# A change to a kernel

A Trainium2 kernel in raw Bass. Each change is traced through the code before it is run; then its result is given, and at the end why.

## The inputs

From the reference program:

~~~python
D_MODEL = 1024
BATCH = 1
SEQ = 512
DEPTH = 1
D_CONV = D_MODEL // 2
CONV_WIDTH = 31
M_INNER = D_MODEL // 2
M_HEADS = 4
M_HEAD_DIM = M_INNER // M_HEADS
QK_CONV_WIDTH = 4
CHUNK = 64
N_GROUPS = 4
E_PER_GROUP = 8
N_EXPERTS = N_GROUPS * E_PER_GROUP
TOP_K = 2
D_EXPERT = D_MODEL // 2
EXPERT_ROWS = 128
RMS_EPS = 1e-6
LN_EPS = 1e-5
IN_WIDTHS = (D_CONV, D_CONV, M_INNER, M_INNER, M_INNER, M_INNER, M_HEADS, M_HEADS, D_MODEL, D_MODEL)
D_IN = 2 * D_CONV + 4 * M_INNER + 2 * M_HEADS + 2 * D_MODEL
DEPTH_2 = 2
N_A_LAYERS = DEPTH_2 // 2
N_B_LAYERS = DEPTH_2 - N_A_LAYERS
A_HEADS = 8
A_DK = 128
A_DV = 128
A_CONV = 4
A_CHUNK = 64
A_QK = A_HEADS * A_DK
A_V = A_HEADS * A_DV
A_IN = 2 * A_QK + 2 * A_V + 2 * A_HEADS
B_HEADS = 16
B_KV_HEADS = 4
B_GROUP = B_HEADS // B_KV_HEADS
B_DH = 64
B_WINDOW = 128
B_BLOCK = 128
FFN_DIM = 2816
FFN_CONV = 3
EPS = 1e-6
_drawn_inputs = setup_inputs
def setup_inputs(seed=0):
    out = dict(first_inputs(seed))
    for name, value in second_inputs(seed + 1).items():
        if name != "x":
            out[name + "_2"] = value
    return out
def setup_inputs(seed=0):
    import zlib
    import numpy as np
    out = dict(_drawn_inputs(seed))
    spreads = {}
    factors = {'g_norm1': 6.671,
     'conv_dw_b': 5.256,
     'conv_ln_g': 8.0,
     'conv_ln_b': 6.669,
     'qk_conv_b': 7.338,
     'm_norm_g': 8.0,
     'g_norm2': 3.239,
     'b_rg': 8.0,
     'b_re': 8.0,
     'kv_norm_2': 3.631,
     'kv_b_2': 3.668,
     'b_norm_2': 6.147,
     'b_b_q_2': 8.0,
     'b_b_o_2': 9.834,
     'f_conv_b_2': 2.992,
     'b_sinks_2': 7.7}
    for name, (base, spread) in spreads.items():
        noise = np.random.default_rng([zlib.crc32(name.encode()), seed]).standard_normal(out[name].shape)
        drawn = base * np.exp(spread * noise) if base else spread * noise
        out[name] = __import__('jax').numpy.asarray(drawn.astype(out[name].dtype))
    for name, factor in factors.items():
        out[name] = (out[name] * factor).astype(out[name].dtype)
    return out
~~~

## The kernel

This version passes the check below. Parts that the changes do not touch are left out, as marked.

~~~python
from contextlib import ExitStack
import numpy as np
import concourse.bass as bass
from concourse import mybir
ALU = mybir.AluOpType
ACT = mybir.ActivationFunctionType
AX = mybir.AxisListType.X
F32 = mybir.dt.float32
F32R = mybir.dt.float32r
I32 = mybir.dt.int32
P = 128
D = 1024
T = 512
KD = D // P
NT = T // P
# ... lines 16 to 25 left out
DH = 8
# ... lines 27 to 30 left out
FT = FF // P
# ... lines 32 to 55 left out
UNITS = UNITS1 + UNITS2
NU1, NU = len(UNITS1), len(UNITS)
UIDX = {n: i for i, n in enumerate(UNITS)}
# ... lines 59 to 64 left out
G_CONV, G_MOUT, G_WOUT, G_AIN, G_AOUT, G_UP0, G_DN0, G_KV, G_WQ, G_WO, G_UP1, G_DN1 = 10, 12, 14, 16, 24, 26, 37, 39, 40, 42, 44, 55
TILE_DONE, UNIT_USED, EMPTIED = [], {}, []
# ... lines 67 to 87 left out
def build(nc, xt_in, wada, wall, wexp, w_if, w_router, w_ab, vecs, rows, b_if, cst_in, ints, att_bias, out_t):
# ... lines 89 to 92 left out
    with ctx:
        def sb(name, shape, dt=F32):
            return ctx.enter_context(nc.sbuf_tensor(name, shape, dt))
        sems = {}
        def S(name):
            if name not in sems:
                sems[name] = ctx.enter_context(nc.semaphore(name))
            return sems[name]
        PS = ctx.enter_context(nc.psum_tensor("PS", [P, 8, 512], F32))
        with ExitStack() as views:
            def view(name, *dims):
                return views.enter_context(nc.sbuf_tensor(name, [P, *dims], F32R))
            h_r = view("h_r", KD, T)
            ring_r = view("ring_r", 2, 8, 512)
            hid_r = view("hid_r", FT, 512)
# ... lines 108 to 113 left out
        ring = sb("ring", [P, 2, 8, 512])
        A = sb("A", [P, 59, 512])
        x = sb("x", [P, KD, T])
        sq = sb("sq", [P, 2, T])
        rstd = sb("rstd", [P, T])
# ... lines 119 to 121 left out
        eps = sb("eps", [P, 4])
# ... lines 123 to 125 left out
        def V(name, i=0, n=1):
            return vec[:, VOFF[name] + i:VOFF[name] + i + n]
# ... lines 128 to 133 left out
        ident, ones = C("ident"), C("ones")
# ... lines 135 to 163 left out
        posi = sb("posi", [P, 2, NT], I32)
        rstdT = sb("rstdT", [P, NT])
        wab = sb("wab", [P, KD, 2 * DH])
        ab = sb("ab", [P, NT, 2 * DH])
        dl = [sb(f"dl{i}", [P, NT, DH]) for i in range(6)]
        glast = sb("glast", [P, DH])
        ab_rows = A[0:2 * DH, 57, :]
        wab_hi, wab_lo = [top_r[:, 12, 256 * i:256 * i + KD * 2 * DH].rearrange("p (a b) -> p a b", b=2 * DH) for i in range(2)]
        sm = [sb(f"sm{i}", [P, 2, 8]) for i in range(4)]
# ... lines 173 to 191 stand in the diff
        hid = [A[:, 40 + j, :] for j in range(2)]
        yb = [A[:, 44 + 2 * j:46 + 2 * j, :] for j in range(2)]
        PAIRS_MIN = 2 * T // T * (T // P) // 2
        PAIRS_MAX = NB // 2
        def a_r(u, n=1):
            for first, size, v in ((0, FT, hid_r), (22, 8, hb_hi_r), (30, 8, w_hi_r), (38, 8, h_hi_r), (46, 13, top_r)):
# ... lines 198 to 204 left out
        def m_weights(p):
            j, part, k = piece(p)
            w = 8 * (3 * j + part - 2)
            lo = ring_r[:, part, k:k + 2, :] if w < 0 else a_r(w + k, 2)
# ... lines 209 to 220 left out
        def freed(eng, g):
            if g >= 0:
                e, n = EMPTIED[g]
                eng.wait_ge(S({"A": "ev_act", "D": "ev_dve", "X": "xt"}[e]), n)
# ... lines 225 to 244 left out
        def _(sp):
# ... lines 246 to 262 left out
            for u in range(2):
                sp.dma_start(ring[:, u], wall[u]).then_inc(S(f"unit{u}"), 16)
            for a in range(4, 8):
                load_ada(a)
            for u in range(2, NU1):
# ... lines 268 to 271 left out
                sp.dma_start(ring[:, u % 2], wall[u]).then_inc(S(f"unit{u % 2}"), 16)
# ... lines 273 to 296 left out
            for u in range(NU1, NU1 + 2):
                sp.dma_start(ring[:, u % 2], wall[u]).then_inc(S(f"unit{u % 2}"), 16)
            sp.dma_start(wab[:], w_ab).then_inc(S("small3"), 16)
            def load(u):
                sp.wait_ge(S("mm"), UNIT_USED[UNITS[u - 2]])
                sp.dma_start(ring[:, u % 2], wall[u]).then_inc(S(f"unit{u % 2}"), 16)
            def load_up(layer):
                u0 = UIDX[f"up{layer}_0"]
                load(u0)
                load(u0 + 1)
                with sp.Fori(0, (FU - 3) // 2) as i:
                    for j in range(2):
                        sp.wait_ge(S("mm"), 8 * i + UNIT_USED[UNITS[u0 + j]])
                        sp.dma_start(ring[:, (u0 + j) % 2], wall[bass.ds(2 * i + u0 + 2 + j, 1)].rearrange("a p k n -> p (a k) n")).then_inc(S(f"unit{(u0 + j) % 2}"), 16)
# ... lines 311 to 317 stand in the diff
                load(u)
            sp.wait_ge(S("xt"), 40)
            sp.dma_start(A[:, 12:20, :], att_bias.rearrange("p a b -> p (a b)").rearrange("p (a b) -> p a b", b=512)).then_inc(S("bias"), 16)
            for u in range(UIDX["w_q1"] + 1, UIDX["up1_0"]):
                load(u)
            load_up(1)
            for u in range(UIDX["down1_0"], NU):
# ... lines 325 to 329 left out
        def _(pe):
# ... lines 331 to 342 left out
            def norm(n, bank):
                for k in range(KD):
                    pe.wait_ge(S("sq"), KD * n + k + 1)
                    mm(PS[:, bank, :], ones, sq[:, k % 2, :], start=k == 0, stop=k == KD - 1).then_inc(S("sq_used"), 1)
# ... lines 347 to 359 left out
            def wait_split(n):
                pe.wait_ge(S("h_lo"), KD * (n + 1))
# ... lines 362 to 468 left out
            with pe.Fori(0, n) as i:
                for p in range(PIECES):
# ... lines 471 to 480 left out
                    _, lo, hi = m_weights(p)
                    for q in range(2):
                        k = k0 + q
                        if part < 2:
                            out, cols = PS[:, 2 + 2 * j + part, :], slice((k % 4) * P, (k % 4 + 1) * P)
                            x_hi, x_lo = xT_hi[j][:, k // 4, cols], xT_lo[j][:, k // 4, cols]
                            first, final = k == 0, k == KD - 1
                        else:
                            out, cols = PS[:, (6 if j == 0 else 4) + k // 4, :], slice((k % 4) * P, (k % 4 + 1) * P)
# ... lines 490 to 505 left out
            for k in range(KD):
                for t in range(NT):
                    last = nc.tensor.transpose(PS[:, k, t * P:(t + 1) * P], A[:, 16 + 2 * t + k // 4, (k % 4) * P:(k % 4 + 1) * P], ident)
                last.then_inc(S("yT"), 1)
            norm(2, 0)
            def w_split(slot, k, cols):
                return w_hi_r[:, k, cols], ring_r[:, slot, k, cols]
            def h_split(k):
# ... lines 514 to 520 stand in the diff
                    pe.wait_ge(S("w_lo"), split_count(UIDX[name], j))
                    if g == G_AIN + 1 and j == 3:
# ... lines 523 to 533 stand in the diff
                pe.wait_ge(S("w_lo"), split_count(UIDX[name], 0))
                for k in range(KD):
                    pe.wait_ge(S("h_lo"), KD * split + k + 1)
                    last = product(PS[:, 4 * (g % 2), :], w_split(unit_slot(name), k, slice(0, P)), h_split(k), k == 0, k == KD - 1)
# ... lines 538 to 540 left out
            def other_tiles(g, tiles):
                name = GROUPS[g][0][0]
                for j in tiles:
                    pe.wait_ge(S("w_lo"), split_count(UIDX[name], j))
                    for k in range(KD):
                        last = product(PS[:, 4 * (g % 2) + j, :], w_split(unit_slot(name), k, slice(j * P, (j + 1) * P)), h_split(k), k == 0, k == KD - 1)
# ... lines 547 to 549 left out
            for k in range(KD):
                last = product(PS[0:2 * DH, 4, :], (wab_hi[:, k, :], wab_lo[:, k, :]), h_split(k), k == 0, k == KD - 1)
            last.then_inc(S("ab_mm"), 1)
            sgroup(G_AIN, h_split)
            pe.wait_ge(S("ab_ev"), 1)
            for t in range(NT):
# ... lines 556 to 570 stand in the diff
            last.then_inc(S("gc_mm"), 1)
            for t in range(NT):
                for which in range(2):
                    if which == 0:
                        pe.wait_ge(S("a_silu"), 24)
                        if t == 1:
                            pe.wait_ge(S("gc"), 1)
                        if t >= 2:
                            pe.wait_ge(S("vt"), t - 1)
                    else:
                        pe.wait_ge(S("l_n"), 16)
                        if t >= 2:
                            pe.wait_ge(S("kt"), t - 1)
# ... lines 584 to 591 left out
            def row_sums(c):
                heads(6 * (c % 2), lambda hd: dl[1][:, c, hd:hd + 1].broadcast_to([P, P]), lambda hd: C("tri_incl")).then_inc(S("d_gc"), 1)
            pe.wait_ge(S("vt"), NT)
            pe.wait_ge(S("kt"), NT)
            row_sums(0)
            row_sums(1)
            for c in range(NT):
                cols = slice(c * P, (c + 1) * P)
                if c:
                    pe.wait_ge(S("d_ua"), 2 * c - 1)
                heads(2, lambda hd: A[:, 8 + hd, cols], lambda hd: A[:, 8 + hd, cols]).then_inc(S("d_kk"), 1)
                if c:
                    pe.wait_ge(S("d_ua"), 2 * c)
                heads(4, lambda hd: A[:, 8 + hd, cols], lambda hd: A[:, hd, cols]).then_inc(S("d_kk"), 1)
                if c + 2 < NT:
# ... lines 607 to 621 stand in the diff
                for hd in range(DH):
# ... lines 623 to 653 stand in the diff
                        for hd in range(4 * s, 4 * s + 4):
                            out = PS[:, 4 + s, (hd % 4) * P:(hd % 4 + 1) * P]
# ... lines 656 to 681 stand in the diff
                other_tiles(g_up, range(1, 4))
                pe.wait_ge(S("std"), n + 1)
                sgroup(g_up + 1, h_split)
                with pe.Fori(0, (FU - 3) // 2) as i:
                    for j in range(2):
                        pe.wait_ge(S("ev_dve"), 8 * i + EMPTIED[g_up + j][1])
                        for t in range(4):
                            pe.wait_ge(S("w_lo"), 8 * i + split_count(u0 + 2 + j, t))
# ... lines 690 to 693 left out
                for m in range(2):
                    g = g_dn + m
                    freed(pe, g - 2)
                    for ui in range(3):
                        u = UIDX[f"down{layer}_{3 * m + ui}"]
                        nk = 8 if ui < 2 else FT - 16
                        for j in range(4):
                            pe.wait_ge(S("w_lo"), split_count(u, j))
# ... lines 702 to 713 left out
            pe.wait_ge(S("w_lo"), split_count(UIDX["kv"], 3))
# ... lines 715 to 720 left out
            pe.wait_ge(S("std"), 6)
# ... lines 722 to 766 left out
        def _(act):
            a_ = nc.scalar.activation
            chain = [0]
            def link(ins):
                chain[0] += 1
                ins.then_inc(S("act"), 1)
                act.wait_ge(S("act"), chain[0])
# ... lines 774 to 776 left out
            def norm(n):
# ... lines 778 to 786 left out
                bank = NORM_BANK[n]
# ... lines 788 to 835 left out
            for hd in range(MH):
# ... lines 837 to 839 left out
                for s in range(NT):
                    bias = gT[:, s, hd:hd + 1]
# ... lines 842 to 868 left out
            def rows_hi(j, count):
                act.wait_ge(S("m_tr"), count)
                a_(xT_hi[j], PS[:, 0:2, :], ACT.Copy).then_inc(S("m_xh"), 1)
            def hidden_hi_T(j, i):
                act.wait_ge(S("m_tr"), m_turn(i, 2 + j))
                a_(hT_hi[j], PS[:, 0, :], ACT.Copy).then_inc(S("m_xh"), 1)
            def y_out(j, used, scattered):
                act.wait_ge(S("m_pc"), used)
                rwait(act, S(f"sc{j}"), scattered)
                a_(yb[j], PS[:, 6 - 2 * j:8 - 2 * j, :], ACT.Copy).then_inc(S(f"m_y{j}"), 1)
# ... lines 879 to 882 left out
            with act.Fori(0, n) as i:
                for p in range(PIECES):
# ... lines 885 to 889 left out
                    a_(hi, w, ACT.Copy).then_inc(S("m_hi"), 1)
# ... lines 891 to 905 left out
            a_(yb[1], PS[:, 4:6, :], ACT.Copy).then_inc(S("m_y1"), 1)
            norm(2)
            def w_hi(u, j, load_count=None, free_count=None, slot=None):
                slot = u % 2 if slot is None else slot
                act.wait_ge(S(f"unit{slot}"), 16 * (u // 2 + 1) if load_count is None else load_count)
                if free_count is not None or u > NU1:
                    act.wait_ge(S("mm"), tile_done(u - 1, j) if free_count is None else free_count)
                a_(w_hi_r[:, :, j * P:(j + 1) * P], ring[:, slot, :, j * P:(j + 1) * P], ACT.Copy).then_inc(S("w_hi"), 1)
            def h_hi(ready, count, src=None, dst=None):
                for k in range(KD):
                    act.wait_ge(S(ready), count - KD + k + 1)
                    a_((h_hi_r if dst is None else dst)[:, k, :], h[:, k, :] if src is None else A[:, src + k, :], ACT.Copy).then_inc(S("h_hi"), 1)
            def x_hi(n, gain_name, first=0, dst=h_hi_r, free=None):
                for k in range(KD):
                    act.wait_ge(S("xt"), KD * (n - 1) + k + 1)
                    if free is not None and k < KD - 1:
                        act.wait_ge(S("h_free"), free + k + 1)
                    a_(dst[:, k, :], x[:, k, :], ACT.Identity, scale=V(gain_name, first + k)).then_inc(S("h_hi"), 1)
            norm(3)
# ... lines 925 to 930 stand in the diff
                    for i in range(2):
                        last = a_(dl[i][:], ab[:, :, DH * i:DH * i + DH], ACT.Abs)
                    link(last)
                    for i in range(2):
                        last = a_(dl[i][:], dl[i][:], ACT.Exp, scale=-1.0)
                    link(last)
                    for i in range(2):
# ... lines 938 to 978 stand in the diff
                if c + 1 < NT:
                    row_factor(c + 1)
                act.wait_ge(S("d_arg"), c + 1)
                a_(attn[c], attn[c], ACT.Exp).then_inc(S("d_D"), 1)
# ... lines 983 to 1000 stand in the diff
                    if c:
# ... lines 1002 to 1024 stand in the diff
                w_hi(u + 2, j)
            x_hi(4, "f_norm", 0, free=0)
            w_hi(u + 2, 3)
            norm(4)
            def ffn(layer, g_up):
                ev0 = EMPTIED[g_up][1] - 4
                u0 = UIDX[f"up{layer}_0"]
                def unit(u, par, i):
                    for j in range(4):
                        w_hi(u0 + par + 1, j, 16 * i + 16 * ((u0 + par + 1) // 2 + 1), 8 * i + tile_done(u0 + par, j))
                        if j < 2:
                            act.wait_ge(S("ev_dve"), 4 * u + ev0 + j + 1)
                            t = A[:, 22 + 4 * par + j, :]
                            a_(t, t, ACT.Silu).then_inc(S("f_act"), 1)
                def hidden(tiles):
                    for t in tiles:
                        act.wait_ge(S("f_hid"), FT * layer + t + 1)
                        a_(hidden_hi(t), A[:, t, :], ACT.Copy).then_inc(S("f_hi"), 1)
# ... lines 1043 to 1097 left out
        def _(dve):
            chain = [0]
            ts, tt, stt, cp = nc.vector.tensor_scalar, nc.vector.tensor_tensor, nc.vector.scalar_tensor_tensor, nc.vector.tensor_copy
            def link(ins):
                chain[0] += 1
                ins.then_inc(S("dve"), 1)
                dve.wait_ge(S("dve"), chain[0])
# ... lines 1105 to 1110 left out
            def w_lo_in(upto):
                while pieces[0] < upto:
                    p = pieces[0]
                    pieces[0] += 1
                    cols = slice((p % 4) * P, (p % 4 + 1) * P)
# ... lines 1116 to 1346 left out
            with dve.Fori(0, n) as i:
                for p in range(PIECES):
                    dve.wait_ge(S("m_hi"), PIECES * i + p + 1)
                    w, lo, hi = m_weights(p)
# ... lines 1351 to 1368 left out
            for k in range(KD):
                dve.wait_ge(S("yT"), k + 1)
                stt(x[:, k, :], PS[:, k, :], mod[:, 40 + k:41 + k], x[:, k, :], ALU.mult, ALU.add).then_inc(S("xt"), 1)
            norm(2, V("g_final", 0, KD), x, "xt")
            def w_lo(u, j, count=None, slot=None):
                slot = u % 2 if slot is None else slot
                dve.wait_ge(S("w_hi"), split_count(u, j) if count is None else count)
                cols = slice(j * P, (j + 1) * P)
                tt(ring_r[:, slot, :, cols], ring[:, slot, :, cols], w_hi_r[:, :, cols].bitcast(F32), ALU.subtract).then_inc(S("w_lo"), 1)
            h_sets = [1]
            def h_lo(src=None):
                for k in range(KD):
                    dve.wait_ge(S("h_hi"), KD * h_sets[0] + k + 1)
                    v, r, top = (h[:, k, :], h_r[:, k, :], h_hi_r[:, k, :]) if src is None else (A[:, src + k, :], top_r[:, k, :], hb_hi_r[:, k, :])
                    tt(r, v, top.bitcast(F32), ALU.subtract).then_inc(S("h_lo"), 1)
                h_sets[0] += 1
            def x_lo(split, ks, gain_name, first=0, dst=h_r, top=h_hi_r, free=None):
                for k in ks:
                    dve.wait_ge(S("h_hi"), KD * split + k + 1)
                    if free is not None and k in free:
                        dve.wait_ge(*free[k])
                    stt(dst[:, k, :], x[:, k, :], V(gain_name, first + k), top[:, k, :].bitcast(F32), ALU.mult, ALU.subtract).then_inc(S("h_lo"), 1)
# ... lines 1391 to 1405 left out
            cp(ab_rows, PS[0:2 * DH, 4, :]).then_inc(S("ab_ev"), 1)
            for m in range(24):
# ... lines 1408 to 1414 left out
                if m == 8:
                    dve.wait_ge(S("ab_ev"), 2)
                    link(ts(dl[5][:], ab[:, :, DH:2 * DH], 0.0, None, ALU.max))
                    link(ts(dl[4][:], ab[:, :, 0:DH], 0.0, None, ALU.min))
                    dve.wait_ge(S("ab_a"), 3)
                    link(tt(dl[0][:], dl[4][:], dl[0][:], ALU.subtract))
                    link(tt(dl[1][:], dl[1][:], dl[5][:], ALU.add))
                    stt(dl[1][:], dl[1][:], -1.0, glast[:].rearrange("p (a b) -> p a b", a=1).broadcast_to([P, NT, DH]), ALU.mult, ALU.mult).then_inc(S("g"), 1)
                w_lo(NU1 + 1 + m // 4, m % 4)
                dve.wait_ge(S("mm"), TILE_DONE[g][m % 4])
# ... lines 1425 to 1439 stand in the diff
                return v.rearrange("p a (b c) -> p (a b) c", c=P)
            def m4(v):
                return v.rearrange("p (a b) -> p a b", b=P)
            dve.wait_ge(S("gc_mm"), 1)
            cp(dl[2][:], PS[:, 7, 0:32].rearrange("p (a b) -> p a b", b=DH)).then_inc(S("gc"), 1)
            dve.wait_ge(S("gc"), 1)
            link(tt(dl[3][:], dl[2][:], dl[0][:], ALU.subtract))
            dve.wait_ge(S("eg"), 1)
            for t in range(NT):
                dve.wait_ge(S("kt"), t + 1)
                tt(k_exp[t], k_tok[t], per_head(dl[4][:, t, :]), ALU.mult).then_inc(S("ke"), 1)
            def decay_arg(c):
                dve.wait_ge(S("d_eg"), c + 1)
                for hd in range(DH):
                    last = stt(attn[c][:, hd, :], PS[:, 6 * (c % 2) + hd // 4, (hd % 4) * P:(hd % 4 + 1) * P], dl[3][:, c, hd:hd + 1], C("after"), ALU.subtract, ALU.add)
                last.then_inc(S("d_arg"), 1)
            decay_arg(0)
# ... lines 1457 to 1470 stand in the diff
                n = 31 - k
# ... lines 1472 to 1488 stand in the diff
            for c in range(NT):
                dve.wait_ge(S("d_lm"), 2 * NT + c + 1)
                cp(q6[64:128, c, :], PS[64:128, c, :]).then_inc(S("d_lv"), 1)
# ... lines 1492 to 1514 stand in the diff
                ev0 = EMPTIED[g_up][1] - 4
                mm0 = TILE_DONE[g_up][0]
                LINKS = 12
                u0 = UIDX[f"up{layer}_0"]
                def unit(u, par, i):
# ... lines 1520 to 1524 left out
                    for j in range(4):
# ... lines 1526 to 1536 left out
                        stt(t[:, 2:T], z[:, 0:T - 2], col("f_conv_w", 3 * layer * 2 * FT), t[:, 2:T], ALU.mult, ALU.add).then_inc(S("ev_dve"), 1)
                    assert done[0] == LINKS
                    dve.wait_ge(S("ev_dve"), 4 * u + (ev0 + 4))
# ... lines 1540 to 1543 left out
                def hidden(tiles):
                    for t in tiles:
                        dve.wait_ge(S("f_hi"), FT * layer + t + 1)
                        tt(hid_r[:, t, :], A[:, t, :], hidden_hi(t).bitcast(F32), ALU.subtract).then_inc(S("f_lo"), 1)
                dve.wait_ge(S("std"), 5 + 2 * layer)
# ... lines 1549 to 1599 left out
            def maxima(n):
# ... lines 1601 to 1605 left out
                bias = A[:, 12 + 4 * m:16 + 4 * m, :].rearrange("p a (b c) -> p (a b) c", c=256)
                if not b:
                    src, bias = src[:, :, P:256], bias[:, :, P:256]
# ... lines 1609 to 1616 left out
            for n in range(2 * NT):
# ... lines 1618 to 1625 left out
                cp(h[:, 4 * m:4 * m + 4, b * P:(b + 1) * P], m4(PS[:, 4 * m, :])).then_inc(S("at_o"), 1)
# ... lines 1627 to 1634 left out
        def _(pool):
# ... lines 1636 to 1672 left out
                rwait(pool, S(f"xg{j}"), 16 * n + 16)
                rwait(pool, S(f"idx{j}"), 16 * n + 16)
            for c in range(NT):
                cols = slice(c * P, (c + 1) * P)
# ... lines 1677 to 1689 stand in the diff
def feat(v):
    return np.ascontiguousarray(v.reshape(-1, P).T)
def pack(I):
    g = {k: np.asarray(v) for k, v in I.items()}
    w_in, ada = g["w_in"][0], g["w_ada"][0]
# ... lines 1695 to 1743 left out
    zero = np.zeros((P, 1), np.float32)
# ... lines 1745 to 1767 left out
~~~

## The check

Each version is built for the chip and then run in the instruction-level simulator with its race detector on. The run must end, and the outputs must be finite and agree with the reference within bounds. A version can fail by a data race, a semaphore race, a deadlock, NaN or inf, wrong values, a read of memory that it has not written, or a refusal by the build. The simulator fills memory that was never written with NaN and refuses most reads of bytes that still belong to an earlier tile.

## Change 1, to the kernel above

~~~diff
--- before.py
+++ after.py
@@ -173,19 +173,22 @@
         def by_head(u):
             return A[:, u:u + 2, :].rearrange("p a (b c) -> p (a b) c", c=P)
         q_dec, kw = A[:, 0:8, :], A[:, 8:16, :]
-        v_tok = [by_head(24 + 2 * c) for c in range(NT)]
-        k_tok = [by_head(32 + 2 * c) for c in range(NT)]
+        v_tok = [by_head(u) for u in (24, 26, 28, 38)]
+        k_tok = [ring[:, 1, 2 * c:2 * c + 2, :].rearrange("p a (b c) -> p (a b) c", c=P) for c in range(NT)]
         attn = [by_head(u) for u in (40, 42, 44, 54)]
         inv = [by_head(46 + 2 * c) for c in range(NT)]
         inv_all = A[:, 46:54, :].rearrange("p a (b c) -> p (a b) c", c=P)
         k_exp = [h[:, 2 * c:2 * c + 2, :].rearrange("p a (b c) -> p (a b) c", c=P) for c in range(NT)]
-        row_exp = [sq[:].rearrange("p a (b c) -> p (a b) c", c=P), ring[:, 1, 4:6, :].rearrange("p a (b c) -> p (a b) c", c=P)]
-        diag = ring[:, 1, 6:8, :].rearrange("p a (b c) -> p (a b) c", c=32)
-        inv_t = ring[:, 1, 0:4, :].rearrange("p a (b c) -> p (a b) c", c=64)
+        row_exp = [sq[:].rearrange("p a (b c) -> p (a b) c", c=P), by_head(34)]
+        diag = A[:, 36:38, :].rearrange("p a (b c) -> p (a b) c", c=32)
+        inv_t = A[:, 30:34, :].rearrange("p a (b c) -> p (a b) c", c=64)
         sub = A[:, 56:58, :].rearrange("p a (b c) -> p (a b) c", c=32)
         sub_t = A[:, 58, :]
         q5 = sq[:].rearrange("p a (b c) -> p (a b) c", c=256)
-        q6 = ring[:, 1, 4:8, :]
+        q6 = A[:, 34:38, :]
+        o_tok = by_head(56)
+        o_sum, o_std = [sb(f"o_{n}", [P, NT, DH]) for n in ("sum", "std")]
+        l_sum = [A[:, u, :] for u in (24, 25, 26, 27, 28, 29, 54, 55, 56, 57, 58)] + [rstd[:]] + [A[:, u, :] for u in (24, 25, 26, 27)]
         g_last = ab[:, :, 0:DH]
         moe_w = [[ring[:, 0], ring[:, 1], A[:, 0:8]], [A[:, 8:16], A[:, 16:24], A[:, 24:32]]]
         xg = [A[:, 32 + 2 * j:34 + 2 * j, :] for j in range(2)]
@@ -311,7 +314,7 @@
                 load(u0 + FU - 1)
             for u in range(NU1 + 2, UIDX["up0_0"]):
                 if u == UIDX["a_out1"]:
-                    sp.wait_ge(S("d_lv"), 4 * NT)
+                    sp.wait_ge(S("d_sm"), 2 * (NT - 1))
                 load(u)
             load_up(0)
             for u in range(UIDX["down0_0"], UIDX["w_q1"] + 1):
@@ -514,7 +517,7 @@
                 return h_hi_r[:, k, :], h_r[:, k, :]
             def hb_split(k):
                 return hb_hi_r[:, k, :], top_r[:, k, :]
-            def sgroup(g, rhs, frees=False):
+            def sgroup(g, rhs, frees=False, sums=None, emptied=None):
                 name = GROUPS[g][0][0]
                 freed(pe, g - 2)
                 for j in range(4):
@@ -523,11 +526,17 @@
                         pe.wait_ge(S("ab_ev"), 2)
                     if g == G_WQ and j == 3:
                         pe.wait_ge(S("rT"), 1)
+                    if emptied is not None:
+                        pe.wait_ge(S("l_ev"), emptied + j + 1)
                     for k in range(KD):
                         last = product(PS[:, 4 * (g % 2) + j, :], w_split(unit_slot(name), k, slice(j * P, (j + 1) * P)), rhs(k), k == 0, k == KD - 1)
                         if frees and j == 3 and k < KD - 1:
                             last.then_inc(S("h_free"), 1)
                     last.then_inc(S("mm"), 1)
+                    if sums is not None:
+                        pe.wait_ge(S("ev_dve"), EMPTIED[g - 1][1] - 4 + j + 1)
+                        pe.wait_ge(S("l_sq"), sums + j + 1)
+                        mm(PS[:, 4 * ((g + 1) % 2) + j, :], ones, sq[:, (sums + j) % 2, :], start=True, stop=True).then_inc(S("l_mm"), 1)
             def first_tile(g, split, n):
                 name = GROUPS[g][0][0]
                 freed(pe, g - 2)
@@ -556,15 +565,9 @@
                 last = nc.tensor.transpose(PS[:, 7, 16 * t:16 * t + 16], ab_rows[:, t * P:(t + 1) * P], ident[0:2 * DH, 0:2 * DH])
             last.then_inc(S("ab_mm"), 1)
             for g in range(1, 8):
-                sgroup(G_AIN + g, h_split)
+                sgroup(G_AIN + g, h_split, sums=4 * (g - 2) if 2 <= g < 6 else None, emptied=4 * (g - 3) if 3 <= g < 7 else None)
             freed(pe, G_AIN + 6)
             freed(pe, G_AIN + 7)
-            for m in range(16):
-                pe.wait_ge(S("l_sq"), m + 1)
-                if m >= 8:
-                    pe.wait_ge(S("l_ln"), m - 7)
-                mm(PS[:, m % 8, :], ones, sq[:, m % 2, :], start=True, stop=True).then_inc(S("l_mm"), 1)
-            pe.wait_ge(S("l_ln"), 16)
             pe.wait_ge(S("g"), 1)
             for c in range(NT):
                 last = mm(PS[:, 7, 8 * c:8 * c + 8], C("tri_incl"), dl[1][:, c, :], start=True, stop=True)
@@ -607,15 +610,15 @@
                     pe.wait_ge(S("d_arg"), c + 1)
                     row_sums(c + 2)
             pe.wait_ge(S("d_ua"), 2 * NT)
-            pe.wait_ge(S("d_X"), 7)
-            pe.wait_ge(S("zero"), 2)
+            pe.wait_ge(S("d_X"), 1)
             for c in range(NT):
                 for hd in range(DH):
                     for lo in (0, 64):
                         last = mm(PS[lo:lo + 64, c, hd * 32:hd * 32 + 32], inv[c][lo:lo + 32, hd, lo:lo + 64], inv_t[lo:lo + 32, DH * c + hd, 0:32], start=True, stop=True)
                 last.then_inc(S("d_lm"), 1)
+            pe.wait_ge(S("d_X"), 5)
             for c in range(NT):
-                pe.wait_ge(S("d_lv"), c + 1)
+                pe.wait_ge(S("d_la"), c + 2)
                 for hd in range(DH):
                     for lo in (0, 64):
                         mm(PS[lo:lo + 32, 4 + c, hd * 32:hd * 32 + 32], q5[lo:lo + 64, c, hd * 32:hd * 32 + 32], inv[c][lo:lo + 64, hd, lo + 32:lo + 64], start=True, stop=True)
@@ -623,31 +626,35 @@
                     last = mm(PS[0:64, 4 + c, 256 + hd * 32:288 + hd * 32], inv[c][0:64, hd, 0:64], q5[0:64, c, hd * 32:hd * 32 + 32], start=True, stop=True)
                 last.then_inc(S("d_lm"), 1)
             for c in range(NT):
-                pe.wait_ge(S("d_lv"), NT + c + 1)
+                pe.wait_ge(S("d_lv"), c + 1)
                 for hd in range(DH):
                     last = mm(PS[64:128, c, hd * 64:hd * 64 + 64], inv[c][0:64, hd, 64:128], inv_t[0:64, DH * c + hd, :], start=True, stop=True)
                 last.then_inc(S("d_lm"), 1)
             for c in range(NT):
-                pe.wait_ge(S("d_lv"), 2 * NT + c + 1)
-                pe.wait_ge(S("d_x5"), 2 * c + 2)
+                pe.wait_ge(S("d_lv"), NT + c + 1)
+                pe.wait_ge(S("d_la"), NT + 2 * c + 3)
                 for hd in range(DH):
                     last = mm(PS[0:64, 4 + c, hd * 64:hd * 64 + 64], q6[64:128, c, hd * 64:hd * 64 + 64], inv[c][64:128, hd, 64:128], start=True, stop=True)
                 last.then_inc(S("d_lm"), 1)
             pe.wait_ge(S("ke"), NT)
             for c in range(NT):
-                pe.wait_ge(S("d_lv"), 3 * NT + c + 1)
+                pe.wait_ge(S("d_lv"), 2 * NT + c + 1)
                 if c >= 2:
-                    pe.wait_ge(S("d_w2"), c - 1)
+                    pe.wait_ge(S("d_la"), 3 * NT + c)
                 heads(2 * (c % 2), lambda hd: k_exp[c][:, hd, :], lambda hd: inv[c][:, hd, :]).then_inc(S("d_lm"), 1)
-            pe.wait_ge(S("d_kd"), NT)
-            pe.wait_ge(S("d_qe"), NT)
+            def o_transposed(c):
+                pe.wait_ge(S("o"), 2 * c + 1)
+                for hd in range(DH):
+                    last = nc.tensor.transpose(PS[:, 2 * (c % 2) + hd // 4, (hd % 4) * P:(hd % 4 + 1) * P], o_tok[:, hd, :], ident)
+                last.then_inc(S("d_ot"), 1)
+            pe.wait_ge(S("d_qk"), 2 * NT + 2)
             for c in range(NT):
                 cols = slice(c * P, (c + 1) * P)
                 o = 2 * (c % 2)
                 if c == 0:
                     for s in range(2):
                         heads(4, lambda hd: inv[0][:, hd, :], lambda hd: v_tok[0][:, hd, :], (s,)).then_inc(S("d_um"), 1)
-                    pe.wait_ge(S("d_w2"), NT)
+                    pe.wait_ge(S("d_la"), 4 * NT + 1)
                 else:
                     for s in range(2):
                         pe.wait_ge(S("d_S"), 2 * (c - 1) + s + 1)
@@ -656,26 +663,27 @@
                             mm(out, inv[c][:, hd, :], v_tok[c][:, hd, :], start=True, stop=False)
                             last = mm(out, kw[:, hd, cols], inv[c - 1][:, hd, :], start=False, stop=True)
                         last.then_inc(S("d_um"), 1)
-                    if c >= 2:
-                        pe.wait_ge(S("d_o"), 2 * (c - 1))
                 for s in range(2):
                     pe.wait_ge(S("d_vs"), 2 * c + s + 1)
                     if c + 1 < NT:
                         heads(6, lambda hd: k_tok[c][:, hd, :], lambda hd: sq[:, s, (hd % 4) * P:(hd % 4 + 1) * P], (s,)).then_inc(S("d_sm"), 1)
+                if c >= 2:
+                    pe.wait_ge(S("o"), 2 * c - 2)
                 for s in range(2):
                     for hd in range(4 * s, 4 * s + 4):
                         out = PS[:, o + s, (hd % 4) * P:(hd % 4 + 1) * P]
                         if c:
-                            mm(out, inv[c - 1][:, hd, :], q_dec[:, hd, cols], start=True, stop=False)
-                        last = mm(out, sq[:, s, (hd % 4) * P:(hd % 4 + 1) * P], attn[c][:, hd, :], start=not c, stop=True)
+                            mm(out, q_dec[:, hd, cols], inv[c - 1][:, hd, :], start=True, stop=False)
+                        last = mm(out, attn[c][:, hd, :], sq[:, s, (hd % 4) * P:(hd % 4 + 1) * P], start=not c, stop=True)
                     last.then_inc(S("d_om"), 1)
-            pe.wait_ge(S("d_o"), 2 * NT)
-            for hd in range(DH):
-                pe.wait_ge(S("l_sq"), 16 + hd + 1)
-                mm(PS[:, hd, :], ones, sq[:, hd % 2, :], start=True, stop=True).then_inc(S("l_mm"), 1)
+                if c:
+                    o_transposed(c - 1)
+            o_transposed(NT - 1)
+            def o_split(k):
+                return hid_r[:, k, :], h_r[:, k, :]
             wait_split(2)
             for m in range(2):
-                sgroup(G_AOUT + m, h_split, frees=m == 1)
+                sgroup(G_AOUT + m, o_split, frees=m == 1)
             def ffn(layer, g_up, g_dn, split, n):
                 u0 = UIDX[f"up{layer}_0"]
                 first_tile(g_up, split, n)
@@ -925,6 +933,11 @@
             for j in range(4):
                 w_hi(NU1, j)
             h_hi("h", KD * 3)
+            def sum_out(i):
+                act.wait_ge(S("l_mm"), i + 1)
+                if i >= 12:
+                    act.wait_ge(S("l_n"), i - 11)
+                a_(l_sum[i], PS[:, 4 * ((i // 4 + 1) % 2) + i % 4, :], ACT.Copy).then_inc(S("l_ev"), 1)
             for m in range(24):
                 if m == 4:
                     act.wait_ge(S("ab_ev"), 2)
@@ -938,41 +951,53 @@
                         a_(dl[i][:], dl[i][:], ACT.Ln, bias=eps[:, 2:3]).then_inc(S("ab_a"), 1)
                     a_(glast[:], R("a_gate")[:, DH:2 * DH], ACT.Exp).then_inc(S("ab_a"), 1)
                 w_hi(NU1 + 1 + m // 4, m % 4)
+                if 6 <= m < 22:
+                    i = m - 6
+                    act.wait_ge(S("a_silu"), i + 1)
+                    if i >= 2:
+                        act.wait_ge(S("l_mm"), i - 1)
+                    a_(sq[:, i % 2, :], A[:, i, :], ACT.Square).then_inc(S("l_sq"), 1)
                 act.wait_ge(S("ev_dve"), EMPTIED[G_AIN][1] - 4 + m + 1)
                 u = A[:, m if m < 16 else 30 + m, :]
                 a_(u, u, ACT.Silu).then_inc(S("a_silu"), 1)
+                if m >= 9:
+                    sum_out(m - 9)
+                if m == 17:
+                    for i in range(8):
+                        act.wait_ge(S("l_ev"), i + 1)
+                        a_(l_sum[i], l_sum[i], ACT.Ln, bias=eps[:, 0:1]).then_inc(S("l_ln"), 1)
+                if m == 18:
+                    for i in range(8):
+                        act.wait_ge(S("l_ln"), i + 1)
+                        a_(l_sum[i], l_sum[i], ACT.Exp, scale=-0.5).then_inc(S("l_r"), 1)
+            sum_out(15)
             for g in (6, 7):
                 for j in range(4):
                     if g == 6:
                         w_hi(NU1 + 7, j)
                     act.wait_ge(S("mm"), TILE_DONE[G_AIN + g][j])
                     a_(A[:, 16 + 4 * (g - 6) + j, :], PS[:, 4 * ((G_AIN + g) % 2) + j, :], ACT.Silu).then_inc(S("ev_act"), 1)
-            act.wait_ge(S("a_silu"), 24)
-            for half in range(2):
-                for m in range(8 * half, 8 * half + 8):
-                    if m >= 2:
-                        act.wait_ge(S("l_mm"), m - 1)
-                    a_(sq[:, m % 2, :], A[:, m, :], ACT.Square).then_inc(S("l_sq"), 1)
-                for m in range(8 * half, 8 * half + 8):
-                    act.wait_ge(S("l_mm"), m + 1)
-                    a_(A[:, 30 + m, :], PS[:, m % 8, :], ACT.Ln, bias=eps[:, 0:1]).then_inc(S("l_ln"), 1)
-            act.wait_ge(S("l_ln"), 16)
-            for m in range(16):
-                a_(A[:, 30 + m, :], A[:, 30 + m, :], ACT.Exp, scale=-0.5).then_inc(S("l_r"), 1)
+                    if g == 6 and j == 0:
+                        for i in range(8, 16):
+                            act.wait_ge(S("l_ev"), i + 1)
+                            a_(l_sum[i], l_sum[i], ACT.Ln, bias=eps[:, 0:1]).then_inc(S("l_ln"), 1)
+                        for i in range(8, 16):
+                            act.wait_ge(S("l_ln"), i + 1)
+                            a_(l_sum[i], l_sum[i], ACT.Exp, scale=-0.5).then_inc(S("l_r"), 1)
+            def heads_of(bank):
+                return PS[:, bank:bank + 2, :].rearrange("p a (b c) -> p (a b) c", c=P)
             act.wait_ge(S("gc"), 1)
             a_(dl[4][:], dl[2][:], ACT.Exp).then_inc(S("eg"), 1)
             for t in range(NT):
                 b = 4 * (t % 2)
                 act.wait_ge(S("vk_mm"), 2 * t + 1)
-                a_(A[:, 24 + 2 * t:26 + 2 * t, :], PS[:, b:b + 2, :], ACT.Copy).then_inc(S("vt"), 1)
+                a_(v_tok[t], heads_of(b), ACT.Copy).then_inc(S("vt"), 1)
                 act.wait_ge(S("vk_mm"), 2 * t + 2)
-                a_(A[:, 32 + 2 * t:34 + 2 * t, :], PS[:, b + 2:b + 4, :], ACT.Copy).then_inc(S("kt"), 1)
-            def heads_of(bank):
-                return PS[:, bank:bank + 2, :].rearrange("p a (b c) -> p (a b) c", c=P)
+                a_(k_tok[t], heads_of(b + 2), ACT.Copy).then_inc(S("kt"), 1)
             def row_factor(c):
                 act.wait_ge(S("d_gc"), c + 1)
                 if c >= 2:
-                    act.wait_ge(S("d_qe"), c - 1)
+                    act.wait_ge(S("d_qk"), 2 * c - 3)
                 a_(row_exp[c % 2], heads_of(6 * (c % 2)), ACT.Exp).then_inc(S("d_eg"), 1)
             row_factor(0)
             for c in range(NT):
@@ -983,18 +1008,36 @@
                 act.wait_ge(S("d_ua"), 2 * c + 1)
                 for lo in range(0, P, 32):
                     last = a_(diag[lo:lo + 32, DH * c:DH * c + DH, :], inv[c][lo:lo + 32, :, lo:lo + 32], ACT.Copy, scale=-1.0)
-                last.then_inc(S("d_E"), 1)
+                last.then_inc(S("d_D"), 1)
+            act.wait_ge(S("d_X"), 1)
+            a_(inv_t[32:64, :, 32:64], inv_t[32:64, :, 0:32], ACT.Copy).then_inc(S("d_la"), 1)
+            act.wait_ge(S("d_qk"), 2 * NT + 2)
+            for c in range(NT):
+                act.wait_ge(S("d_lm"), c + 1)
+                for lo in (32, 96):
+                    last = a_(q5[lo:lo + 32, c, :], PS[lo:lo + 32, c, 0:256], ACT.Copy)
+                last.then_inc(S("d_la"), 1)
             for c in range(NT):
                 act.wait_ge(S("d_lm"), NT + c + 1)
                 for lo in (0, 64):
-                    a_(inv[c][lo:lo + 32, :, lo + 32:lo + 64], PS[lo:lo + 32, 4 + c, 0:256].rearrange("p (a b) -> p a b", b=32), ACT.Copy, scale=-1.0).then_inc(S("d_x5"), 1)
+                    a_(inv[c][lo:lo + 32, :, lo + 32:lo + 64], PS[lo:lo + 32, 4 + c, 0:256].rearrange("p (a b) -> p a b", b=32), ACT.Copy, scale=-1.0).then_inc(S("d_la"), 1)
             for c in range(NT):
                 act.wait_ge(S("d_lm"), 4 * NT + c + 1)
-                a_(kw[:, :, c * P:(c + 1) * P], heads_of(2 * (c % 2)), ACT.Copy, scale=-1.0).then_inc(S("d_w2"), 1)
-            def o_out(c):
-                for s in range(2):
-                    act.wait_ge(S("d_om"), 2 * c + s + 1)
-                    a_(h[:, 4 * s:4 * s + 4, c * P:(c + 1) * P], PS[:, 2 * (c % 2) + s, :].rearrange("p (a b) -> p a b", b=P), ACT.Copy).then_inc(S("d_o"), 1)
+                a_(kw[:, :, c * P:(c + 1) * P], heads_of(2 * (c % 2)), ACT.Copy, scale=-1.0).then_inc(S("d_la"), 1)
+            u = UIDX["a_out0"]
+            def o_squares(c, s):
+                act.wait_ge(S("d_om"), 2 * c + s + 1)
+                for hd in range(4 * s, 4 * s + 4):
+                    last = a_(A[:, 58, 0:P], PS[:, 2 * (c % 2) + s, (hd % 4) * P:(hd % 4 + 1) * P], ACT.Square, accum_out=o_sum[:, c, hd:hd + 1])
+                if s:
+                    link(last)
+            def o_factor(c):
+                link(a_(o_std[:, c, :], o_sum[:, c, :], ACT.Ln, bias=eps[:, 0:1], scale=1.0 / P))
+                a_(o_std[:, c, :], o_std[:, c, :], ACT.Exp, scale=-0.5).then_inc(S("d_os"), 1)
+            def o_hi(c):
+                cols = slice(c * P, (c + 1) * P)
+                act.wait_ge(S("o"), 2 * c + 2)
+                a_(hid_r[:, 0:DH, cols], h[:, :, cols], ACT.Copy).then_inc(S("h_hi"), 2)
             for c in range(NT):
                 for s in range(2):
                     act.wait_ge(S("d_um"), 2 * c + s + 1)
@@ -1002,23 +1045,15 @@
                         act.wait_ge(S("d_om"), 2 * (c - 1) + s + 1)
                     a_(sq[:, s, :], PS[:, 4 + s, :], ACT.Copy).then_inc(S("d_vs"), 1)
                 if c:
-                    o_out(c - 1)
-            o_out(NT - 1)
-            act.wait_ge(S("d_o"), 2 * NT)
-            u = UIDX["a_out0"]
-            for j in range(4):
-                w_hi(u, j)
-            for hd in range(DH):
-                if hd >= 2:
-                    act.wait_ge(S("l_mm"), 16 + hd - 1)
-                a_(sq[:, hd % 2, :], h[:, hd, :], ACT.Square).then_inc(S("l_sq"), 1)
-            for hd in range(DH):
-                act.wait_ge(S("l_mm"), 16 + hd + 1)
-                last = a_(A[:, 46 + hd, :], PS[:, hd, :], ACT.Ln, bias=eps[:, 0:1], scale=1.0 / P)
-            link(last)
-            for hd in range(DH):
-                a_(A[:, 46 + hd, :], A[:, 46 + hd, :], ACT.Exp, scale=-0.5).then_inc(S("l_r"), 1)
-            h_hi("o", DH)
+                    o_factor(c - 1)
+                w_hi(u, c)
+                if c >= 2:
+                    o_hi(c - 2)
+                for s in range(2):
+                    o_squares(c, s)
+            o_factor(NT - 1)
+            o_hi(NT - 2)
+            o_hi(NT - 1)
             for j in range(4):
                 w_hi(u + 1, j)
             for j in range(3):
@@ -1425,15 +1460,15 @@
                 dst = A[:, m if m < 16 else 30 + m, :]
                 src = PS[:, 4 * (g % 2) + m % 4, :]
                 conv(dst, src, 4, lambda j: V("a_conv_w", 24 * j + m), None).then_inc(S("ev_dve"), 1)
+                if m in (20, 21):
+                    for i in range(4 * (m - 20), 4 * (m - 20) + 4):
+                        dve.wait_ge(S("l_r"), i + 1)
+                        stt(A[:, i, :], A[:, i, :], float(P) ** -0.5, l_sum[i], ALU.mult, ALU.mult).then_inc(S("l_n"), 1)
             for j in range(4):
                 w_lo(NU1 + 7, j)
-            for m in range(16):
-                dve.wait_ge(S("l_r"), m + 1)
-                r = A[:, 30 + m, :]
-                if m < 8:
-                    stt(A[:, m, :], A[:, m, :], float(P) ** -0.5, r, ALU.mult, ALU.mult).then_inc(S("l_n"), 1)
-                else:
-                    tt(A[:, m, :], A[:, m, :], r, ALU.mult).then_inc(S("l_n"), 1)
+            for i in range(8, 16):
+                dve.wait_ge(S("l_r"), i + 1)
+                tt(A[:, i, :], A[:, i, :], l_sum[i], ALU.mult).then_inc(S("l_n"), 1)
             def per_head(v, n=DH):
                 return v.rearrange("p (a b) -> p a b", b=1).broadcast_to([P, n, P])
             def h3(v):
@@ -1457,14 +1492,14 @@
             for c in range(NT):
                 if c + 1 < NT:
                     decay_arg(c + 1)
-                dve.wait_ge(S("d_D"), c + 1)
+                dve.wait_ge(S("d_D"), 2 * c + 1)
                 cp(dl[5][:, c, :], attn[c][:, :, P - 1]).then_inc(S("d_dl"), 1)
                 dve.wait_ge(S("d_kk"), 2 * c + 1)
                 tt(inv[c], h3(PS[:, 2:4, :]), attn[c], ALU.mult).then_inc(S("d_ua"), 1)
                 dve.wait_ge(S("d_kk"), 2 * c + 2)
                 dve.wait_ge(S("d_dl"), c + 1)
                 tt(attn[c], h3(PS[:, 4:6, :]), attn[c], ALU.mult).then_inc(S("d_ua"), 1)
-            dve.wait_ge(S("d_E"), NT)
+            dve.wait_ge(S("d_D"), 2 * NT)
             link(nc.vector.transpose(sub, diag.rearrange("p m i -> p i m")))
             link(nc.vector.memset(sub.rearrange("p i r -> p (i r)")[:, 0:1024:33], 1.0))
             for k in range(1, 31):
@@ -1472,17 +1507,10 @@
                 t = sub_t[:, 0:n * k].rearrange("p (i r) -> p i r", r=k)
                 link(tt(t, sub[:, k + 1:32, k:k + 1].broadcast_to([P, n, k]), sub[:, k:k + 1, 0:k].broadcast_to([P, n, k]), ALU.mult))
                 link(tt(sub[:, k + 1:32, 0:k], sub[:, k + 1:32, 0:k], t, ALU.add))
-            for b in range(4):
-                lo = 32 * b
+            nc.vector.transpose(inv_t[:, :, 0:32].rearrange("p m r -> p r m"), sub.rearrange("p i r -> p r i")).then_inc(S("d_X"), 1)
+            for lo in range(0, P, 32):
                 nc.vector.transpose(inv_all[lo:lo + 32, :, lo:lo + 32].rearrange("p m i -> p i m"), sub[lo:lo + 32]).then_inc(S("d_X"), 1)
-                if b < 3:
-                    c0 = 32 * (b % 2)
-                    nc.vector.transpose(inv_t[lo:lo + 32, :, c0:c0 + 32].rearrange("p m r -> p r m"), sub[lo:lo + 32].rearrange("p i r -> p r i")).then_inc(S("d_X"), 1)
-            for c in range(NT):
-                dve.wait_ge(S("d_lm"), c + 1)
-                for lo in (32, 96):
-                    last = cp(q5[lo:lo + 32, c, :], PS[lo:lo + 32, c, 0:256])
-                last.then_inc(S("d_lv"), 1)
+            dve.wait_ge(S("d_la"), 1)
             for c in range(NT):
                 dve.wait_ge(S("d_lm"), NT + c + 1)
                 ts(inv_t[32:64, DH * c:DH * c + DH, 0:32], PS[32:64, 4 + c, 256:512].rearrange("p (a b) -> p a b", b=32), -1.0, None, ALU.mult).then_inc(S("d_lv"), 1)
@@ -1492,23 +1520,44 @@
             for c in range(NT):
                 dve.wait_ge(S("d_lm"), 3 * NT + c + 1)
                 ts(inv[c][0:64, :, 64:128], PS[0:64, 4 + c, :].rearrange("p (a b) -> p a b", b=64), -1.0, None, ALU.mult).then_inc(S("d_lv"), 1)
-            for c in range(NT - 1):
-                for s in range(2):
-                    dve.wait_ge(S("d_sm"), 2 * c + s + 1)
-                    if c == 0:
-                        cp(A[:, 46 + s, :], PS[:, 6 + s, :]).then_inc(S("d_S"), 1)
-                        continue
-                    dve.wait_ge(S("d_S"), 2 * (c - 1) + s + 1)
-                    for hd in range(4 * s, 4 * s + 4):
-                        last = stt(inv[c][:, hd, :], inv[c - 1][:, hd, :], g_last[:, c, hd:hd + 1], PS[:, 6 + s, (hd % 4) * P:(hd % 4 + 1) * P], ALU.mult, ALU.add)
-                    last.then_inc(S("d_S"), 1)
-            for j in range(4):
-                w_lo(UIDX["a_out0"], j)
-            for hd in range(DH):
-                dve.wait_ge(S("l_r"), 16 + hd + 1)
-                link(stt(h[:, hd, :], h[:, hd, :], V("a_onorm"), A[:, 46 + hd, :], ALU.mult, ALU.mult))
-                tt(h[:, hd, :], h[:, hd, :], A[:, 16 + hd, :], ALU.mult).then_inc(S("o"), 1)
-            h_lo()
+            def state(c, s):
+                dve.wait_ge(S("d_sm"), 2 * c + s + 1)
+                if c == 0:
+                    cp(A[:, 46 + s, :], PS[:, 6 + s, :]).then_inc(S("d_S"), 1)
+                    return
+                dve.wait_ge(S("d_S"), 2 * (c - 1) + s + 1)
+                for hd in range(4 * s, 4 * s + 4):
+                    last = stt(inv[c][:, hd, :], inv[c - 1][:, hd, :], g_last[:, c, hd:hd + 1], PS[:, 6 + s, (hd % 4) * P:(hd % 4 + 1) * P], ALU.mult, ALU.add)
+                last.then_inc(S("d_S"), 1)
+            def o_scaled(c):
+                dve.wait_ge(S("d_os"), c + 1)
+                if c:
+                    dve.wait_ge(S("d_ot"), c)
+                tt(o_tok, h3(PS[:, 2 * (c % 2):2 * (c % 2) + 2, :]), per_head(o_std[:, c, :]), ALU.mult).then_inc(S("o"), 1)
+            def o_gated(c):
+                cols = slice(c * P, (c + 1) * P)
+                dve.wait_ge(S("d_ot"), c + 1)
+                stt(h[:, :, cols], h3(PS[:, 2 * (c % 2):2 * (c % 2) + 2, :]), V("a_onorm"), A[:, 16:24, cols], ALU.mult, ALU.mult).then_inc(S("o"), 1)
+            def o_lo(c):
+                cols = slice(c * P, (c + 1) * P)
+                dve.wait_ge(S("h_hi"), KD * h_sets[0] + 2 * c + 2)
+                tt(h_r[:, :, cols], h[:, :, cols], hid_r[:, 0:DH, cols].bitcast(F32), ALU.subtract).then_inc(S("h_lo"), 2)
+            for c in range(NT):
+                if c < NT - 1:
+                    for s in range(2):
+                        state(c, s)
+                if c:
+                    o_scaled(c - 1)
+                w_lo(UIDX["a_out0"], c)
+                if c >= 2:
+                    o_lo(c - 2)
+                if c:
+                    o_gated(c - 1)
+            o_scaled(NT - 1)
+            o_gated(NT - 1)
+            o_lo(NT - 2)
+            o_lo(NT - 1)
+            h_sets[0] += 1
             residual(G_AOUT, 0, next_unit=UIDX["a_out1"])
             last_residual(G_AOUT + 1, 3, "f_norm", 0, UIDX["up0_0"])
             def ffn(layer, g_up, g_dn):
@@ -1677,13 +1726,13 @@
                 pool.wait_ge(S("d_eg"), c + 1)
                 nc.gpsimd.tensor_copy(g_last[:, c, :], row_exp[c % 2][:, :, P - 1])
                 pool.wait_ge(S("d_kk"), 2 * c + 2)
-                nc.gpsimd.tensor_tensor(q_dec[:, :, cols], q_dec[:, :, cols], row_exp[c % 2], ALU.mult).then_inc(S("d_qe"), 1)
+                nc.gpsimd.tensor_tensor(q_dec[:, :, cols], q_dec[:, :, cols], row_exp[c % 2], ALU.mult).then_inc(S("d_qk"), 1)
                 pool.wait_ge(S("d_dl"), c + 1)
                 pool.wait_ge(S("ke"), c + 1)
-                nc.gpsimd.tensor_tensor(k_tok[c], k_tok[c], dl[5][:, c, :].rearrange("p (a b) -> p a b", b=1).broadcast_to([P, DH, P]), ALU.mult).then_inc(S("d_kd"), 1)
-            pool.wait_ge(S("d_qe"), NT)
-            nc.gpsimd.memset(q5, 0.0).then_inc(S("zero"), 1)
-            nc.gpsimd.memset(inv_t[0:32, :, 32:64], 0.0).then_inc(S("zero"), 1)
+                nc.gpsimd.tensor_tensor(k_tok[c], k_tok[c], dl[5][:, c, :].rearrange("p (a b) -> p a b", b=1).broadcast_to([P, DH, P]), ALU.mult).then_inc(S("d_qk"), 1)
+            pool.wait_ge(S("d_qk"), 2 * NT)
+            nc.gpsimd.memset(q5, 0.0).then_inc(S("d_qk"), 1)
+            nc.gpsimd.memset(inv_t[0:32, :, 32:64], 0.0).then_inc(S("d_qk"), 1)
 NORM_BANK = [0, 0, 0, 0, 4, 0, 4, 4]
 def slab(w, k0, nk, c0, nc_=512):
     return w[k0 * P:(k0 + nk) * P, c0:c0 + nc_].reshape(nk, P, nc_).transpose(1, 0, 2)
~~~

### Trace

1. Hunks in order.
 - Views: k_tok moves to ring[:,1], v_tok[3] to A 38:40, diag to A 36:38, inv_t to A 30:34, row_exp[1] to A 34:36, q6 to A 34:38. New: o_tok (A 56:58), o_sum, o_std, l_sum (16 slots).
 - SP: the load of a_out1 waits d_sm >= 6 in place of d_lv >= 16.
 - PE: sgroup gets sums/emptied; the l_mm loop goes; the solver waits change to d_la, d_X and d_lv counts; output matmuls swap operands; o_transposed is added; a_out reads hid_r/h_r.
 - ACT: squares, sum_out, Ln and Exp are interleaved; d_E merges into d_D; d_la is new; o_squares, o_factor, o_hi are added.
 - DVE: early l_n; d_D counts; fewer transposes; state, o_scaled, o_gated, o_lo.
 - Pool: d_qe, d_kd and zero merge into d_qk.

2. Sums in sgroup. Groups g=2..5 carry sums=0,4,8,12. Inside, `g` is G_AIN+g, so `EMPTIED[g - 1][1] - 4 + j + 1` is the emptying of tile j of the previous group, whose bank 4*((g+1)%2)+j receives the sum. G_AIN=16, so g=18 writes main banks 0-3 and sums 4-7. Sum i uses bank 4*((i//4+1)%2)+i%4: i=0 gives 4. ACT reads the same formula. Matches.
 Group 3 main tile j (banks 4-7) waits l_ev >= 0+j+1: sum j was copied. Group 4 (banks 0-3) waits 4+j+1, group 6 waits 12+j+1. Group 7 writes banks 4-7, where sums 8-11 stood (group 4), and group 5 waited for those at 8+j+1. The sum in group g+1's bank precedes that group's next tile. Closed.

3. Can this deadlock? ACT iteration m: w_hi for unit NU1+1+m//4; Square i=m-6 waits a_silu i+1 and l_mm i-1; Silu waits ev_dve of tile m; sum_out(m-9) waits l_mm m-8.
 At m=6, Square 0 needs a_silu 1. At m=9, sum_out(0) needs l_mm 1: issued by PE after group 2 tile 0 (m=8), needing ev_dve of tile 4 and l_sq 1. Group 2 tile 0 needs weights w_lo at unit NU1+2 tile 0, supplied by w_hi at m=4. Good.
 Square i=3 at m=9 waits l_mm 2, which follows PE tile m=9 (group 2, j=1), weights at m=5, l_sq 2 at m=7. Then PE tile 12 (group 3, j=0) waits l_ev 1 from m=9; its sum 4 waits l_sq 5 at m=10 and ev_dve tile 8. sum_out(4) at m=13 needs l_mm 5. Silu 13 at m=13 needs PE tile 13: it waits l_ev 2, from m=10. Fine.
 m=17: Silu 17 needs PE tile 17 (group 4, j=1), l_ev 6 from m=14. PE before it issues sum 8 (l_sq 9 at m=14). sum_out(8) at m=17 needs l_mm 9, after tile 16. Fine. m=23: Square none (m<22 ends with i=15 at m=21); sum_out(14) needs l_mm 15, after PE tile 22 (group 5 j=2), l_sq 15 at m=20. Silu 23 needs PE tile 23: l_ev 12 from m=20. Then sum_out(15) after loop. i>=12 waits l_n i-11: sum_out(12) at m=21 waits l_n 1.
 DVE gives l_n after conv m=20, waiting l_r 1, from ACT m=18. DVE's conv 20 needs TILE_DONE 20, which needs w_lo for group 5; DVE itself issues w_lo at m=16..19 for unit NU1+5. sum_out(15) needs l_n 4, from DVE m=20. Conv 21 needs only l_r up to 8 from m=18. No cycle.

4. Square buffer: Square i into sq[i%2] waits l_mm i-1, so sum i-2 has read it. For sums+j parity: i%2 equal. Is sq in use by norm(3) still? The norm completes earlier; PE's sq reads of norm 3 precede std, on which h depends. Closed.

5. l_sum slots. Slots 24-29, 54-58, rstd, then 24-27. The conv tiles m>=16 sit at A[30+m]=46..53. ab_rows is A[0:16,57], read by PE transposes before group 1; sum 9 (slot 57) is copied after l_mm 10. sub_t etc. are later. wab_hi and wab_lo are in top_r slot 12 = A slot 58 (46+12); PE reads them before group 0. Slot 58 is sum 10: ordered through l_mm. rstd for sum 11: h of norm 3 was made from rstd by DVE; last h is consumed by h_hi before. Ordered.
 hb_hi_r at 22..29 and w_hi_r at 30..37, h_hi_r at 38..45 of A: a_r lists `(22, 8, hb_hi_r), (30, 8, w_hi_r), (38, 8, h_hi_r), (46, 13, top_r)`. So slots 24-29 are hb_hi_r, which serves the later layer; h_split uses h_hi_r. Slots 30-37 are w_hi_r.
 Therefore k_tok's old place 32:40 was w_hi_r, and now inv_t 30:34, row_exp 34:36 and diag 36:38 are w_hi_r; v_tok[3] at 38:40 is h_hi_r. These are free after group 7 until w_hi(a_out0).
 Slots 12-15 reuse of 24-27: stt i=0..3 read l_sum[i] then l_n; sum_out(12+k) waits l_n k+1. Closed.

6. w_hi of a_out0. `w_hi(u, c)` in the output loop writes w_hi_r[:, :, c*128:...], all 8 slots, A 30:38. Live there: inv_t (last read by PE at the third stage, d_lm to 12), row_exp[1], diag, q6 (fourth stage d_lm 16). At the loop, d_um>=1 is after `d_qk` and kw waits, PE in order after the solver; the d_lm completions 17-20 awaited by ACT follow. Safe. Old w_hi at this point was after d_o.
 W_lo writes ring_r[:, slot of a_out0]. `ring` parity: a_out0 is in units NU1+8 (8 A-in groups), while k_tok holds ring[:,1] where a_out1 will go: SP waits before a_out1, so a_out1 has slot 1 and a_out0 slot 0. Consistent with the old use of ring[:,1]. The last A-in unit in slot 1 (NU1+7) is read through ring_r by group 7 before kt writes; kt waits vk_mm after group 7. The l_n wait 16 precedes too.
 Is the unit load of NU1+9 gated otherwise? load waits mm for u-2, plus d_sm 6. k_tok reads: d_sm matmuls c=0..2 only; k_tok[3] is read by ke (k_exp), by Pool's multiply, and kT? k_exp: DVE tt counted in ke, and PE waits ke 4 before d_lm 17; Pool's k_tok[3] multiply counts in d_qk 8, awaited at 10 before d_um. d_sm 6 follows. Closed.

7. d_qk counts. Pool per c: q_dec, then k_tok. Row_factor(c>=2) waits 2c-3: c=2 needs 1, the q_dec of chunk 0; c=3 needs 3, q_dec of chunk 1. Pool completes in order per increment? Both increments are on one queue; the Trainium skill states that GpSimd is per-Q7 strict FIFO, and an instruction completes when all eight cores are done, so count 1 cannot come from the second. g_last copy reads row_exp earlier on the same cores, same partitions. Memset count 10: two memsets after 8. The Pool k_tok wait: d_dl c+1 and ke c+1. Does waiting d_dl in chunk 0 before q_dec of chunk 1 make a cycle? Pool order is unchanged from before. row_factor(2) needs only d_qk 1. row_factor(3) issued at ACT c=2 needs count 3, the q_dec of chunk 1, which comes behind k_tok[0]; k_tok[0] needs d_dl 1 and ke 1. Both done earlier by DVE c=0. Good.

8. d_D merge. ACT: per c, row_factor(c+1), Exp (count 2c+1), diag copies waiting d_ua 2c+1 (count 2c+2). DVE waits 2c+1 for Exp of c: ACT is FIFO, and Exp c comes after diag c-1. Diag c-1 waits d_ua 2c-1, given by DVE at c-1. DVE's decay_arg(c+1) precedes. Fine. Any other d_D waiters unseen? PE hunks show none. Does the diag increment on the last of four only cover all? ACT FIFO completes in order.

9. Memory: diag at 36:38, row_exp[1] at 34:36, memset q5=sq (row_exp[0]) after d_qk 8. inv_t zeros [0:32, :, 32:64] in A 30:34. DVE transpose writes inv_t[:, :, 0:32] over all 128 partitions; ACT copies inv_t[32:64, :, 0:32] to cols 32:64 same partitions. Old: c0 = 32*(b%2): b=1 wrote cols 32:64 of partitions 32:64; the new copy reproduces that. b=0 and b=2 wrote cols 0:32. Stage 1 reads inv_t[lo:lo+32, ., 0:32] for lo 0, 64: same. Then DVE overwrites inv_t[32:64, ., 0:32] after `d_la` 1, so ACT's read is done.
 The single transpose: 4-D shapes; input sub "p r i" is 32x32 blocks across all partitions, as with `nc.vector.transpose(sub, diag...)`, which ran over 128. Output permuted view is as before. Legal on that form.

10. d_X: 1 after inv_t, then 4 more, total 5. Stage 1 on PE waits only d_X>=1, yet it reads inv[c][lo:lo+32, hd, lo:lo+64] as the stationary operand, the diagonal block lo:lo+32 included. These are written by the `inv_all` transposes, counts 2..5. Is that reading right? The old wait was 7.
 The slice inv[c][lo:lo+32, hd, lo:lo+64] covers cols lo..lo+31, which the four transposes overwrite for lo=0 (count 2) and lo=64 (count 4). So PE's read at count 1 has nothing ordering it against the DVE writes of inv_all[0:32, :, 0:32].

11. Is there any other wait between? PE: `d_ua` 2*NT, `d_X` 1, then immediately the matmuls. DVE: after the d_X 1 transpose the loop issues the writes with no wait. PE runs concurrently. PE then waits d_X 5 only after stage 1.
 Do the values matter? Output partitions lo..lo+31 come from cols lo:lo+32, and only PS[lo+32.., 0:256] (lo 32, 96) is copied into q5, so those rows are discarded; numerically harmless. The race stays: DVE write and PE read of A 46:54, partitions 0-31 and 64-95, overlapping bytes. The first inv_all transpose writes partitions 0:32 cols 0:32 of every head and chunk, exactly the bytes read by inv[0][0:32, hd, 0:64]. PE reading cols 0..63 of head hd overlaps.

12. Remaining places, briefly. d_la counts: 1, then 4 (PE waits c+2), then 8 more (NT+2c+3 = 7,9,11,13), kw 4 (to 17). `3*NT+c` at c=2 is 14, first kw; final 4*NT+1=17. Correct. d_lv: 4 inv_t, 4 q6, 4 inv: waits c+1, NT+c+1, 2NT+c+1 match. q6 overwrites 34:38 after diag and row_exp are dead. o_tok at 56:58 follows sub; o_squares scratch at 58 after sub_t. Accum scratch written repeatedly by ACT in order, with no wait between that covers the earlier squares. o_squares and o_scaled read one PSUM bank: d_os orders them. o_transposed writes the bank after o 2c+1; the next output into it waits o 2c-2. h_hi by 2 per chunk totals 8. Apart from that scratch, these close.

13. Weighing. The clear fault is in steps 10 and 11: an unordered DVE write of inv_all against the PE stage-1 read after d_X 1, met on every schedule because the detector needs only the absence of an order. Values would likely survive, no deadlock was found, and the space growth is two small tiles. The forecast is a data race on inv between VectorE and TensorE.

Verdict before the run: it fails with a data race (chance of passing: 9 in 100).

### Result

The version failed with a data race.

~~~text
RaceCondition: Single-core race (core 0)
READ(A) without proper synchronization with prior op WRITE(A) which is DVE instruction #1289, but this READ is only synchronized with DVE instructions through #1288.
Prior Instruction I-11013 : DVE StreamTranspose out=[dt.float32@A_set+23552:[[30208, 32], [1, 32], [128, 32]]] in=[dt.float32@A_set+28672:[[30208, 32], [1, 1024]]]  update:S[d_X]++1
Current Instruction I-3463 :  PE Matmult wait:S[d_X]>=1 out=[dt.float32@PS_set:[[4096, 64], [1, 32]]] in=[dt.float32@A_set+15360:[[30208, 32], [1, 32]], dt.float32@A_set+23552:[[30208, 32], [1, 64]]] start_tensor_calc=True stop_tensor_calc=True tile_size=(32, 64) tile_position=(0, 0) 
~~~

## Why change 1 failed

Another version passed the same check. Against the failing version:

~~~diff
--- before.py
+++ after.py
@@ -610,7 +610,7 @@
                     pe.wait_ge(S("d_arg"), c + 1)
                     row_sums(c + 2)
             pe.wait_ge(S("d_ua"), 2 * NT)
-            pe.wait_ge(S("d_X"), 1)
+            pe.wait_ge(S("d_X"), 3)
             for c in range(NT):
                 for hd in range(DH):
                     for lo in (0, 64):
@@ -1028,7 +1028,7 @@
             def o_squares(c, s):
                 act.wait_ge(S("d_om"), 2 * c + s + 1)
                 for hd in range(4 * s, 4 * s + 4):
-                    last = a_(A[:, 58, 0:P], PS[:, 2 * (c % 2) + s, (hd % 4) * P:(hd % 4 + 1) * P], ACT.Square, accum_out=o_sum[:, c, hd:hd + 1])
+                    last = a_((rstd if s else sub_t)[:, (hd % 4) * P:(hd % 4 + 1) * P], PS[:, 2 * (c % 2) + s, (hd % 4) * P:(hd % 4 + 1) * P], ACT.Square, accum_out=o_sum[:, c, hd:hd + 1])
                 if s:
                     link(last)
             def o_factor(c):
@@ -1508,7 +1508,7 @@
                 link(tt(t, sub[:, k + 1:32, k:k + 1].broadcast_to([P, n, k]), sub[:, k:k + 1, 0:k].broadcast_to([P, n, k]), ALU.mult))
                 link(tt(sub[:, k + 1:32, 0:k], sub[:, k + 1:32, 0:k], t, ALU.add))
             nc.vector.transpose(inv_t[:, :, 0:32].rearrange("p m r -> p r m"), sub.rearrange("p i r -> p r i")).then_inc(S("d_X"), 1)
-            for lo in range(0, P, 32):
+            for lo in (0, 64, 32, 96):
                 nc.vector.transpose(inv_all[lo:lo + 32, :, lo:lo + 32].rearrange("p m i -> p i m"), sub[lo:lo + 32]).then_inc(S("d_X"), 1)
             dve.wait_ge(S("d_la"), 1)
             for c in range(NT):
~~~

Stage 1 on TensorE waits `pe.wait_ge(S("d_X"), 1)` and then reads `inv[c][lo:lo+32, hd, lo:lo+64]` for `lo` 0 and 64. Increment 1 belongs to the `inv_t` transpose. The transposes into `inv_all[lo:lo + 32, :, lo:lo + 32]` come after it and bring counts 2 to 5, so `lo` 0 gives 2 and `lo` 64 gives 4. The message names this pair: write #1289 at A_set+23552 (46 × 512, the start of `inv`), with the matmul ordered only through #1288.

The passing kernel waited `d_X` 7, which was all its transposes that raise `d_X` (four plus three).

The repair reorders the loop to `(0, 64, 32, 96)` and waits 3, so both blocks that stage 1 reads are complete. That is a cure: the blocks left for counts 4 and 5 lie in other partitions. The repair also changes the scratch output of `o_squares`, which has no part in the pair that the message names.

The rule comes from the message and the code: a semaphore count covers only the increments up to it. On a chip the race would exist, but by the code its bytes reach only output rows 0-31 and 64-95. `q5` copies rows from 32 and 96 only, and the other rows are overwritten later. So the printed code shows no wrong value; a chip was not run.

The trace in hindsight. The forecast was right, and by the true cause: steps 10 and 11 found the count, the `lo` 0 block and the pair that the message names.

Step 5 is false in part: "k_tok's old place 32:40 was w_hi_r". `w_hi_r` covers 30 to 37, so 38 and 39 belonged to `h_hi_r`.

Step 11 is false in "exactly the bytes read": the transpose writes columns 0 to 31 of the 64 columns read, half of them. Step 9 is false in "4-D shapes": the views `inv_t` and `sub` have three dimensions.

Its remark that the values would survive agrees with the code but was not run. The run stopped at this race, so by itself it settles none of the closures in step 12. The repaired version passed with that code unchanged except the scratch of `o_squares`, so the closure "Accum scratch written repeatedly by ACT in order" is the one left open. In the failing version the eight squares of a chunk write the same `A[:, 58, 0:P]` with no wait between them that covers the earlier ones, and the repair gives each its own 128 columns of `sub_t` or `rstd`; no run shown tells whether the check would have refused the old form.

To carry over. When a wait is lowered because producers were merged or reordered, list which increment each count stands for. Then check every byte the consumer's full operand slice reads, including columns whose results are discarded.
